# A change to a kernel

A Trainium2 kernel in raw Bass. Each change is traced through the code before it is run; then its result is given, and at the end why.

## The inputs

From the reference program:

~~~python
D_MODEL = 1024
BATCH = 1
SEQ = 256
DEPTH = 4
DEC_BATCH = 8
DEC_SEQ = 1
PAST_LEN = 256
PAGE_SIZE = 128
N_MIXERS = 3
N_LAYERS_A = (DEPTH + 2) // 3
N_LAYERS_B = (DEPTH + 1) // 3
N_LAYERS_C = DEPTH // 3
EPS = 1e-6
A_CHUNK = 128
A_HALF = 3 * D_MODEL
A_GROUPS = 8
A_GROUP_DIM = A_HALF // A_GROUPS
GLA_HEADS = 4
GLA_DK = D_MODEL // 2 // GLA_HEADS
GLA_DV = D_MODEL // GLA_HEADS
GLA_GATE_RANK = 16
GLA_GATE_NORM = 16.0
GLA_CHUNK = 64
GLA_PROJ = 2 * GLA_HEADS * GLA_DK + 2 * GLA_HEADS * GLA_DV + GLA_GATE_RANK
MOBA_HEADS = 16
MOBA_DH = D_MODEL // MOBA_HEADS
MOBA_BLOCK = 256
MOBA_TOPK = 3
MOBA_QBLK = 8
REL_BUCKETS = 32
REL_MAX_DIST = 128
D_FF = -(-8 * D_MODEL // (3 * 256)) * 256
kernel_name = "interleaved_sgu_gla_moba_decoder_step"
~~~

The reference program's inputs, by name, type and shape:

~~~text
x_prompt: float32 [1, 256, 1024]
x_sample: float32 [8, 1, 1024]
cache_k: float32 [1, 20, 128, 16, 64]
cache_v: float32 [1, 20, 128, 16, 64]
page_table: int32 [8, 2]
state_gla: float32 [1, 8, 4, 128, 256]
norm_mix: float32 [4, 1024]
norm_ffn: float32 [4, 1024]
norm_final: float32 [1024]
w_in_a: float32 [2, 1024, 6144]
ln_a_g: float32 [2, 3072]
ln_a_b: float32 [2, 3072]
w_s_a: float32 [2, 8, 128, 128]
b_s_a: float32 [2, 8, 128]
w_out_a: float32 [2, 3072, 1024]
w_in_b: float32 [1, 1024, 3088]
w_gate_b: float32 [1, 16, 512]
b_gate_b: float32 [1, 512]
gn_b: float32 [1, 256]
w_out_b: float32 [1, 1024, 1024]
w_in_c: float32 [1, 1024, 3072]
w_out_c: float32 [1, 1024, 1024]
rel_bias: float32 [32, 16]
w_up: float32 [4, 1024, 5632]
w_down: float32 [4, 2816, 1024]
~~~

## The kernel

This version passes the check below. Parts that the changes do not touch are left out, as marked.

~~~python
from contextlib import ExitStack
import concourse.bass as bass
from concourse import mybir
import numpy as np
F32 = mybir.dt.float32
F32R = mybir.dt.float32r
I32 = mybir.dt.int32
ALU = mybir.AluOpType
ACT = mybir.ActivationFunctionType
AX = mybir.AxisListType
P = 128
D = 1024
DC = D // P
SEQ = 256
# ... lines 15 to 19 left out
HALF = 3 * D
# ... lines 21 to 28 left out
MH, DH = 16, 64
NPAGES = 2
# ... lines 31 to 40 left out
SLOTS = 2
# ... lines 42 to 73 left out
    def did(self, instruction, name):
        assert self.names[self.at] == name, (self.names[self.at], name)
        self.at += 1
        instruction.then_inc(self.sem, 1)
# ... lines 78 to 101 left out
def build(nc, A):
    ph = make_plan()
    with ExitStack() as ctx:
# ... lines 105 to 107 left out
        ps = [allps[:, b, :] for b in range(8)]
# ... lines 109 to 111 left out
        def sb(name, shape, dt=F32):
            size = int(np.prod(shape[1:])) * 4
# ... lines 114 to 116 left out
        def over(name, host, offset, shape, dt=F32):
            start_of[name] = start_of[host] + offset
            return nc.alloc_sbuf_tensor_at(name, shape, dt, offset=start_of[host] + offset)
# ... lines 120 to 133 left out
        ones = sb("ones", [P, SEQ])
        ident = sb("ident", [P, P])
        halves = sb("halves", [P, 2])
        own = sb("own", [P, NSAMP])
# ... lines 138 to 141 left out
        table = sb("table", [1, NSAMP * NPAGES], I32)
# ... lines 143 to 152 left out
        acth = sb("acth", [P, HC, TOK], F32R)
        actl = sb("actl", [P, HC, TOK], F32R)
        feat = sb("feat", [P, HC, TOK])
        vt = sb("vt", [P, NBLK, HALF])
        vts = sb("vts", [NSAMP, HALF])
        assert top[0] <= 229344, top[0]
        TAIL = DC * TOK * 4
        xin = over("xin", "vt", 0, [P, NBLK + 1, D])
        col_rows = over("col_rows", "vt", 4 * 3 * D, [COLS, P])
        ln_rows = over("ln_rows", "vt", 4 * 3 * D + 512, [4 * HC, P])
        yout = over("yout", "acth", 0, [P, NBLK + 1, D])
        xs = over("xs", "feat", TAIL, [P, DC, TOK])
        x_sq = over("x_sq", "feat", 0, [P, DC, TOK])
        ws_nat = over("ws_nat", "acth", 0, [P, GROUPS, P])
        row_sum = over("row_sum", "acth", 4096, [P, GROUPS, P])
        ws_bias = over("ws_bias", "acth", 8192, [P, GROUPS, P])
        ln_shift = over("ln_shift", "actl", HC * (TOK - P) * 4, [P, HC, P])
# ... lines 170 to 182 left out
        v_tok = over("v_tok", "vt", 0, [P, NBLK, GH * DV])
        kd_tok = over("kd_tok", "vt", 12288, [P, NBLK, GH * DK])
        att = over("att", "vt", 16384, [P, GH, NBLK, P])
        att01 = over("att01", "vt", 20480, [P, GH, P])
        rr = over("rr", "vt", 22528, [P, GH, SEQ])
        lk = over("lk", "vt", 26624, [P, GH, SEQ])
        fade = over("fade", "vt", 30720, [P, GH * SEQ])
        ks = over("ks", "vt", 35840, [P, GH, NSAMP])
        ea = over("ea", "vt", 35968, [P, GH, NSAMP])
        v_rows = over("v_rows", "vt", 36096, [DC * NSAMP, P])
        v_flat = over("v_flat", "vt", 36608, [P, NSAMP, DC])
        states_up = over("states_up", "vt", 0, [P, NSAMP // 2, GH, DV])
        s_fin = over("s_fin", "vt", 16384, [P, GH, DV])
        v_row = over("v_row", "vt", 24576, [P, 2, D])
        v_scratch = nc.dram_tensor("sample_values", [NSAMP, D], F32)
        level_mask = over("level_mask", "gs", 0, [P, len(LEVELS), P], I32)
        o_sq = over("o_sq", "tbuf", 0, [P, DC, TOK])
        qz = over("qz", "acth", 0, [P, GH, NSAMP, 32])
        no_q = over("no_q", "acth", 4096, [P, P])
        loga = over("loga", "acth", TAIL, [P, GH, TOK])
        zt = over("zt", "acth", TAIL + 4224, [P, GH, TOK])
        one_step = over("one_step", "acth", TAIL + 8448, [P, GH, SEQ])
        rank_hi = over("rank_hi", "acth", TAIL + 12544, [P, DC, RANK], F32R)
        rank_lo = over("rank_lo", "acth", TAIL + 13056, [P, DC, RANK], F32R)
        gl = over("gl", "acth", TAIL + 13568, [RANK, TOK])
        states = over("states", "actl", TAIL, [P, NSAMP // 2, GH, DV])
        hstd = over("hstd", "actl", 2048, [P, TOK])
        hinv = over("hinv", "actl", 3104, [P, TOK])
        o_tok = over("o_tok", "actl", 4224, [P, DV])
        qk = over("qk", "actl", 5312, [P, GH, NSAMP])
        v_qk = over("v_qk", "actl", 5440, [P, DC, NSAMP])
        o_raw = over("o_raw", "actl", 5696, [P, DC, NSAMP])
        strip = over("strip", "acth", TAIL, [P, MH, 2 * P])
        tail_pages = over("tail_pages", "actl", TAIL, [P, 4, D])
        feat_pages = over("feat_pages", "feat", 2 * TAIL, [P, 2, D])
        q_row = over("q_row", "acth", 0, [P, 2, D])
        sel = over("sel", "tbuf", 0, [QROWS, NSAMP, P], F32R)
        q_split = over("q_split", "vts", 0, [QROWS, D], F32R)
        q_copies = over("q_copies", "gbuf", 0, [P, DC, QROWS // NSAMP, NSAMP])
        prod = over("prod", "actl", 0, [P, 2, D])
        relb = over("relb", "gs", 0, [BUCKETS, NSAMP, MH])
        of_strip = over("of_strip", "gs", 512, [BUCKETS, STRIP + 1])
        rows = over("rows", "gs", 2048, [MH, STRIP + 1])
        of_past = over("of_past", "sqsum", 0, [BUCKETS, SEQ + 1])
        sc = over("sc", "sq", 0, [P, NPAGES, P])
        logit = over("logit", "tbuf", 0, [P, 2, 2, 3 * P])
        prob_t = over("prob_t", "xl", 0, [P, 2, 2, 3 * P])
        slog = over("slog", "xl", 6144, [P, SEQ + 1])
        ext = over("ext", "xh", 0, [P, D])
        xh_page = over("xh_page", "xh", 0, [P, D])
        new_qk = over("new_qk", "xh", 4096, [P, DC, NSAMP])
        new_z = over("new_z", "xh", 4352, [P, NSAMP, DC, 2])
        new_own = over("new_own", "xh", 4864, [P, NSAMP])
        new_p = over("new_p", "xh", 4896, [NSAMP, P])
        sp_tok = over("sp_tok", "xh", 5408, [P, NPAGES, NSAMP, 2 * MH])
        scratch = nc.dram_tensor("bias_by_distance", [MH, STRIP + 1], F32)
        raw_landed = [sem(f"raw_landed{s}") for s in range(SLOTS)]
# ... lines 240 to 303 left out
        new_z_made = sem("new_z_made")
# ... lines 305 to 342 left out
        def stream(sp, name):
# ... lines 344 to 354 left out
            if name[0] == "out" and name[1] % 3:
# ... lines 356 to 358 left out
                else:
                    body(0, 0, lambda sp, n: sp_keys(sp, 3 * DC // 2 + n))
                    sp_pages(sp, NPG + 4, NPG + PAGE_SLOTS + 4)
                    sp_pages(sp, NPG + PAGE_SLOTS + 4, 2 * NPG)
# ... lines 363 to 392 left out
        def split_next(eng, name, i, t, half, last=False):
# ... lines 394 to 444 left out
            p0, t0 = at["piece"], at["tile"]
# ... lines 446 to 687 left out
        def scalar_setup(act):
            act.dma_start(ident[:, :], A["c_ident"]).then_inc(const_landed, 16)
            act.dma_start(halves[:, :], A["c_halves"]).then_inc(const_landed, 16)
            act.dma_start(own[:, :], A["c_own"]).then_inc(const_landed, 16)
# ... lines 692 to 694 left out
        def pe_load(pe):
            pe.wait_ge(const_landed, 64)
            pe.wait_ge(cols_landed, 80)
            pe.transpose(TURN[0][:, 0:COLS], col_rows[:, :], ident[0:COLS, 0:COLS]).then_inc(cols_turned, 1)
            pe.wait_ge(in_landed, 32)
            for m in range(DC):
# ... lines 701 to 704 left out
                pe.transpose(bank[:, SEQ:TOK], xin[0:NSAMP, NBLK, m * P:(m + 1) * P],
                             ident[0:NSAMP, 0:NSAMP]).then_inc(tile_made, 1)
# ... lines 707 to 709 left out
        def vector_load(dve):
            dve.memset(eps[:, :], EPS).then_inc(ones_done, 1)
            dve.memset(ones[:, :], 1.0).then_inc(ones_done, 1)
# ... lines 713 to 750 left out
        VS_GROUPS = 5
# ... lines 752 to 758 left out
        def pool_sgu(pool, layer):
            s = sgu_number(layer)
            at = ph[("in", layer)]
            pool.wait_ge(tile_made, 1) if layer == 0 else pool.wait_ge(mm_done, 2 * at["piece"])
# ... lines 763 to 771 left out
            for n, (lo, hi) in enumerate(VS_ROWS):
                sgu_s.wait(pool, (f"row{n}", s))
                pool.dma_start(rows[lo:hi, :], vs_row[0:hi - lo, n, :]).then_inc(vs_stored, 16)
        VS_ROWS = ((0, 5 * HC), (5 * HC, NSAMP * HC))
        def pe_sgu(pe, layer, new_norm):
# ... lines 777 to 796 left out
            for i in range(2 * HC):
# ... lines 798 to 815 left out
                if i == 8:
                    pe.wait_ge(ws_masked, s + 1)
                    pe.wait_ge(rms_done, new_norm + 1)
                    for g in range(GROUPS):
                        pe.transpose(W_BANKS[g // 4][:, (g % 4) * P:(g % 4 + 1) * P], ws_nat[:, g, :],
                                     ident[:, :]).then_inc(ws_turned, 1)
# ... lines 822 to 846 left out
        def vector_sgu(dve, layer):
# ... lines 848 to 850 left out
            did, wv, ws, wt = sgu_v.did, sgu_v.wait, sgu_s.wait, sgu_t.wait
# ... lines 852 to 910 left out
            def gate(c):
# ... lines 912 to 914 left out
                dve.tensor_tensor(u, u, prompt_cols(vt, c), ALU.mult).then_inc(gated, 1)
                if c % 4 == 3 and c < 4 * VS_GROUPS or c >= 4 * VS_GROUPS:
                    lo = c - 3 if c < 4 * VS_GROUPS else c
# ... lines 918 to 985 left out
        def scalar_sgu(act, layer):
# ... lines 987 to 993 left out
            def high(c):
# ... lines 995 to 998 left out
                act.activation(acth[:, c, :], feat[:, c, :], ACT.Copy).then_inc(ah_done, 1)
# ... lines 1000 to 1072 left out
        def pe_final(pe):
            pe.wait_ge(bank_read, LAST + 6)
            for c in range(DC):
                if c == 6:
# ... lines 1077 to 1079 left out
                    for b in range(NBLK + 1):
                        n, side = (P, slice(b * P, b * P + P)) if b < NBLK else (NSAMP, slice(SEQ, TOK))
                        pe.matmul(ps[2][0:n, b:b + 1], sqsum[:, side], ones[:, 0:1], start=True, stop=False,
                                  skip_group_check=True)
# ... lines 1084 to 1090 left out
                pe.transpose(ps[c // 4][0:NSAMP, side], xs[:, c, SEQ:TOK], ident[:, :]).then_inc(tile_made, 1)
# ... lines 1092 to 1165 left out
        def pe_gla_in(pe, new_norm):
            p0, t0, w = IN1["piece"], IN1["tile"], gla_v.wait
            for i in range(3 * DC):
# ... lines 1169 to 1194 left out
                if i == DC:
                    w(pe, "r0")
                    gla_s.wait(pe, "lk")
                    for h in HEADS:
                        for b in range(NBLK):
                            at = (h % 2) * SEQ + b * P
                            mm = pe.matmul(DIAGONAL[h // 2][:, at:at + P], lk[:, h, b * P:(b + 1) * P],
                                           feat[:, h, b * P:(b + 1) * P], start=True, stop=True,
                                           skip_group_check=True)
# ... lines 1204 to 1222 left out
        def level_scores(pe, n):
# ... lines 1224 to 1230 left out
            else:
                for h in HEADS:
                    for b in range(NBLK):
                        at = (h * NBLK + b) * P // 2
                        for k0 in range(0, P, max(2 * m, STRIPE)):
# ... lines 1236 to 1238 left out
                            mm = pe.matmul(SCORES[k0:k0 + keys, at + k0 // 2:at + (k0 + width) // 2]
                                           .rearrange("p (n m) -> p n m", m=m),
                                           lk[:, h, b * P + k0:b * P + k0 + keys], right, start=True, stop=True,
                                           skip_group_check=True, tile_position=(0, k0))
            gla_t.did(mm, f"lv{n}")
        def sample_output(pe, b):
            if b == 0:
                gla_v.wait(pe, "qz")
                pe.matmul(SAMPLE_O[:, 0:DV], no_q[:, :], ones[:, 0:DV], start=True, stop=False,
                          skip_group_check=True)
# ... lines 1249 to 1274 left out
        def prompt_output(pe, h):
# ... lines 1276 to 1279 left out
            if h == 3:
                gla_v.wait(pe, "os")
# ... lines 1282 to 1318 left out
        def vector_gla_in(dve):
            did, wv, ws, wt = gla_v.did, gla_v.wait, gla_s.wait, gla_t.wait
# ... lines 1321 to 1389 left out
        def first_level(dve):
            did, wv, ws = gla_v.did, gla_v.wait, gla_s.wait
# ... lines 1392 to 1409 left out
        def level(dve, n):
            did, wv, wt = gla_v.did, gla_v.wait, gla_t.wait
# ... lines 1412 to 1441 left out
        def sample_sum(dve):
            did, wv, wt = gla_v.did, gla_v.wait, gla_t.wait
# ... lines 1444 to 1467 left out
        def mixed_lo(dve, c, k):
            dve.wait_ge(ah_done, G0["act"] + c + k)
            dve.tensor_tensor(actl[:, c:c + k, :], feat[:, DC + c:DC + c + k, :],
                              acth[:, c:c + k, :].bitcast(F32), ALU.subtract).then_inc(al_done, k)
        def mixed_hi(act, name, c, k):
            gla_v.wait(act, name)
            act.activation(acth[:, c:c + k, :], feat[:, DC + c:DC + c + k, :], ACT.Copy).then_inc(ah_done, k)
        def scalar_gla_in(act):
            did, wv, ws, wt = gla_s.did, gla_v.wait, gla_s.wait, gla_t.wait
            p0, t0 = IN1["piece"], IN1["tile"]
# ... lines 1478 to 1481 left out
            for i in range(3 * DC):
# ... lines 1483 to 1486 left out
                if i == 3:
                    wv(act, "z3")
# ... lines 1489 to 1494 left out
                if i == 6:
                    wv(act, "loga")
# ... lines 1497 to 1499 left out
                if i == DC - 1:
                    act.wait_ge(bank_read, t0 + DC)
                    did(act.activation(lk[:, :, :], feat[:, GH:2 * GH, 0:SEQ], ACT.Copy), "lk")
                    did(act.activation(ks[:, :, :], feat[:, GH:2 * GH, SEQ:TOK], ACT.Copy), "ks")
                if DC <= i < 2 * DC:
                    c = i - DC
                    wt(act, f"tv{c}")
                    did(act.activation(v_tok[:, :, c * P:(c + 1) * P], TURN[c % 2][:, 0:SEQ]
                                       .rearrange("p (b t) -> p b t", b=NBLK), ACT.Copy), f"tv{c}")
                if i == 2 * DC - 1:
                    act.wait_ge(bank_read, t0 + 2 * DC)
                    did(act.activation(v_flat[:, :, :], feat[:, DC:2 * DC, SEQ:TOK]
                                       .rearrange("p c b -> p b c"), ACT.Copy), "vf")
                    wt(act, "so7")
                    did(act.activation(o_tok[:, :], SAMPLE_O[:, 0:DV], ACT.Copy), "otok")
                if i == 2 * DC:
                    wt(act, "ot")
                    did(act.activation(v_rows[:, :], SAMPLE_O[0:DC * NSAMP, VROW_AT:VROW_AT + P], ACT.Copy),
# ... lines 1518 to 1520 left out
                if i == 2 * DC + 1:
                    output_done(act, GH - 1)
                    wv(act, "os")
                    ws(act, "gain")
                    for e in range(2):
                        mm = act.activation(feat[:, DC + e:2 * DC:2, SEQ:TOK], o_raw[:, e:DC:2, :], ACT.Copy,
# ... lines 1527 to 1529 left out
                if i == 2 * DC + 2:
                    wt(act, "hs")
# ... lines 1532 to 1547 left out
        def output_done(act, h):
            gla_t.wait(act, f"o{h}")
            gla_s.wait(act, "gain")
            for e in range(2):
                mm = act.activation(feat[:, DC + 2 * h + e, 0:SEQ], OUTPUTS[h][:, e * SEQ:(e + 1) * SEQ],
                                    ACT.Copy, scale=small[:, 14 + e:15 + e])
# ... lines 1554 to 1557 left out
        def scalar_state(act, m):
            if m == 2:
                for b in range(NBLK):
                    gla_t.wait(act, f"kt{b}")
                    gla_s.did(act.activation(kd_tok[:, b, :], TURN[b][:, :], ACT.Copy), f"kt{b}")
            if m == 4:
                for e in range(2):
                    gla_t.wait(act, f"st{e}")
                    gla_s.did(act.activation(s_fin[:, 2 * e:2 * e + 2, :], (ps[7], ps[5])[e][:, :]
                                             .rearrange("p (h v) -> p h v", h=2), ACT.Copy), f"sf{e}")
        def scalar_sample(act, i, h):
            b = i - 1
            if 0 <= b < NSAMP:
                act.wait_ge(state_landed[b % 4], 16 * (2 + b // 4 + 1))
                state = states_up[:, b % 4, h, :]
                gla_s.did(act.activation(state, state, ACT.Copy, scale=ea[:, h, b:b + 1]), f"sm{b}_{h}")
# ... lines 1574 to 1593 left out
        def sp_raw_states(sp, piece):
            if piece == 5:
                sp.wait_ge(mm_done, 2 * IN1["piece"])
            for b in RAW_STATES.get(piece, ()):
# ... lines 1598 to 1606 left out
        def sp_load_value(sp, b):
            sp.dma_start(v_row[:, b % 2, :], v_scratch.ap()[b:b + 1, :].broadcast_to([P, D]))\
# ... lines 1609 to 1621 left out
                sp_load_sample(sp, piece - 2)
            b, odd = (piece - 8) // 2, piece % 2
            if 0 <= b < NSAMP and not odd:
                sp_store_sample(sp, b)
            if 0 <= b < 4 and odd:
                sp.wait_ge(state_stored[b], 16)
                sp_load_sample(sp, b + 4)
            if piece == 2 * NSAMP + 8:
                for slot in range(4):
                    sp.wait_ge(state_stored[slot], 32)
        M0, IN2 = ph[("mix", 2)], ph[("in", 2)]
        NPG = NSAMP * NPAGES
        MP = MH // 2
        moba_v = Steps(sem("moba_vector"),
# ... lines 1636 to 1666 stand in the diff
            if NPG + PAGE_SLOTS <= n < NPG + PAGE_SLOTS + 4:
                return (xh_page[:, :], prod[:, 1, :], vt[:, 0, D:2 * D], vt[:, 1, D:2 * D])[n % 4]
            n = n % (4 if n >= NPG + PAGE_SLOTS else PAGE_SLOTS)
            return vt[:, n, 0:D] if n < 2 else feat_pages[:, n - 2, :] if n < 4 else tail_pages[:, n - 4, :]
        def value_place(n):
            n -= NPG
            return n if n < PAGE_SLOTS + 4 else n % 4
        def page_of(n):
            if n < NPG:
                return n
            turn, group = (n - NPG) // 4, (n - NPG) % 4
            return NPAGES * (2 * group + turn // NPAGES) + turn % NPAGES
        def load_page(eng, n):
            page = page_of(n)
            cache = A["cache_k"] if n < NPG else A["cache_v"]
            number = eng.value_load(table[0:1, page:page + 1], min_val=0, max_val=NPOOL - 1)
            eng.dma_start(page_slot(n), cache[0][bass.ds(number, 1), :, :, :]
                          .rearrange("a p h d -> p (a h d)"))\
                .then_inc(keys_landed[n % PAGE_SLOTS] if n < NPG else values_landed[value_place(n)], 16)
# ... lines 1686 to 1688 left out
        def pool_moba(pool):
# ... lines 1690 to 1702 left out
            pool.dma_start(A["k_new_prompt"][0, 0].rearrange("(b p) h d -> p b (h d)", p=P),
                           vt[:, :, D:2 * D]).then_inc(k_stored, 16)
            store(pool, A["k_new_sample"][0].rearrange("b o h d -> (b o) (h d)"), vts[:, D:2 * D])
            pool.wait_ge(mm_done, 2 * ph[("out", 2)]["piece"])
            pool.memset(sp_tok[:, :, :, :], 0.0).then_inc(new_z_made, 1)
# ... lines 1708 to 1710 left out
            pool.tensor_tensor(new_z[:, :, :, :], new_qk[:, :, :].rearrange("p c b -> p b c").unsqueeze(3)
                               .broadcast_to([P, NSAMP, DC, 2]),
                               halves[:, :].unsqueeze(1).unsqueeze(1).broadcast_to([P, NSAMP, DC, 2]), ALU.mult)\
                .then_inc(new_z_made, 1)
            pool.wait_ge(unturned, 2 * (IN2["turn"] + 2 * DC))
            store(pool, A["v_new_prompt"][0, 0].rearrange("(b p) h d -> p b (h d)", p=P),
                  vt[:, :, 2 * D:3 * D])
            store(pool, A["v_new_sample"][0].rearrange("b o h d -> (b o) (h d)"), vts[:, 2 * D:3 * D])
# ... lines 1719 to 1729 left out
        def sp_pages(sp, first, last):
            for n in range(first, last):
                if n < NPG + PAGE_SLOTS:
                    sp.wait_ge(keys_multiplied, n - PAGE_SLOTS + 1)
                elif n == NPG + PAGE_SLOTS:
                    sp.wait_ge(mm_done, 2 * IN2["piece"] + 3 * DC)
                elif n == NPG + PAGE_SLOTS + 1:
                    sp.wait_ge(keys_summed, NPG)
                elif n < NPG + PAGE_SLOTS + 4:
# ... lines 1739 to 1745 left out
        LATE_SPLITS = {3 + n: (IN2["piece"] + 3 * DC // 2 + n // 2, n % 2) for n in range(2 * SLOTS)}
# ... lines 1747 to 1749 left out
        def pe_score(pe, k):
            for e in range(2):
                r = slice(DH * e, DH * e + DH)
                pe.matmul(SB[:, e, 0:SEQ], feat[r, k, P:SEQ], feat[r, DC + k, 0:SEQ],
                          start=True, stop=True, skip_group_check=True)
                mm = pe.matmul(SB[:, e, SEQ:SEQ + P], feat[r, k, 0:P], feat[r, DC + k, 0:P],
                               start=True, stop=True, skip_group_check=True)
            moba_t.did(mm, f"s{k}")
        def vector_logits(dve, k):
# ... lines 1759 to 1762 left out
            for n, (lo, hi) in enumerate(BLOCKS):
                for e in range(2):
                    moba_v.did(dve.tensor_tensor_reduce(
                        out=logit[:, i, e, lo:hi], in0=SB[:, e, lo:hi], in1=by_key(2 * k + e, hi - lo),
                        op0=ALU.add, op1=ALU.min, scale=-1.0, scalar=FAR,
                        accum_out=softs[:, i, 0, n, e:e + 1]), f"l{'ab'[n]}{k}_{e}")
        def scalar_exps(act, k):
            i = k % 2
            for n, (lo, hi) in enumerate(BLOCKS):
                for e in range(2):
                    moba_v.wait(act, f"l{'ab'[n]}{k}_{e}")
                    moba_s.did(act.activation(logit[:, i, e, lo:hi], logit[:, i, e, lo:hi], ACT.Exp,
# ... lines 1775 to 1777 left out
        def pe_heads(pe, new_norm):
            t0, p0, q0 = IN2["tile"], IN2["piece"], IN2["turn"]
            def turn(m):
# ... lines 1781 to 1787 left out
                for b in range(NBLK):
                    pe.transpose(out[:, b * P:(b + 1) * P], src[:, b * P:(b + 1) * P], ident[:, :])
                pe.transpose(out[0:NSAMP, SEQ:SEQ + P], src[:, SEQ:TOK], ident[:, :]).then_inc(turned, 1)
            for i in range(3 * DC):
# ... lines 1792 to 1805 left out
                if i == 5:
                    pe.wait_ge(rinv_done, IN2["norm"])
                    for b in range(NBLK + 1):
                        n = P if b < NBLK else NSAMP
                        mm = pe.matmul(TURN2[1][0:n, b:b + 1], rinv[:, b * P:b * P + n], ident[:, 0:1],
                                       start=True, stop=True, skip_group_check=True)
# ... lines 1812 to 1822 left out
                if i in SPREAD_AT:
# ... lines 1824 to 1827 left out
                    for e in range(2):
                        mm = pe.matmul(QB[:, e, :], sel[:, b, :], q_split[:, e * 512:(e + 1) * 512], start=True,
                                       stop=True, skip_group_check=True)
# ... lines 1831 to 1869 left out
        def key_scores(dve, n):
            b = n // NPAGES
            dve.wait_ge(keys_landed[n % PAGE_SLOTS], 16 * (n // PAGE_SLOTS + 1))
            dve.wait_ge(q_ready, b + 1)
            dve.tensor_tensor(prod[:, n % 2, :], page_slot(n), q_row[:, b % 2, :], ALU.mult)\
                .then_inc(keys_multiplied, 1)
            dve.wait_ge(keys_multiplied, n + 1)
            dve.tensor_reduce(sc[:, n % NPAGES, b * MH:(b + 1) * MH], prod[:, n % 2, :]
                              .rearrange("p (h d) -> p h d", h=MH), AX.X, ALU.add)\
                .then_inc(keys_summed, 1)
        def scalar_heads(act):
            p0, q0, t0 = IN2["piece"], IN2["turn"], IN2["tile"]
            def finish_turn(m):
                act.wait_ge(turned, q0 + m - DC + 1)
                bank, side = TURN2[m % 2], slice(m * P, (m + 1) * P)
                if m < 2 * DC:
                    act.activation(vt[:, :, side], bank[:, 0:SEQ].rearrange("p (b t) -> p b t", b=NBLK),
                                   ACT.Copy).then_inc(unturned, 1)
                    act.activation(vts[:, side], bank[0:NSAMP, SEQ:SEQ + P], ACT.Copy).then_inc(unturned, 1)
                    return
                for b in range(NBLK):
                    mm = act.activation(vt[:, b, side], bank[:, b * P:(b + 1) * P], ACT.Copy,
                                        scale=rinv_t[:, b:b + 1])
                mm.then_inc(unturned, 1)
                act.activation(vts[:, side], bank[0:NSAMP, SEQ:SEQ + P], ACT.Copy,
                               scale=rinv_t[0:NSAMP, NBLK:NBLK + 1]).then_inc(unturned, 1)
            scalar_rms(act, IN2["norm"] - 1)
            for i in range(3 * DC):
                p, half, slot = p0 + i // 2, i % 2, i // 2 % SLOTS
                if i == DC:
                    act.wait_ge(bank_read, t0 + DC)
                    act.activation(q_copies[:, :, :, :], feat[:, 0:DC, SEQ:TOK].unsqueeze(2)
                                   .broadcast_to([P, DC, QROWS // NSAMP, NSAMP]), ACT.Copy)\
# ... lines 1903 to 1907 left out
                if i == 6:
                    act.wait_ge(rinv_turned, 1)
                    act.activation(rinv_t[:, 0:NBLK], TURN2[1][:, 0:NBLK], ACT.Copy)
                    act.activation(rinv_t[0:NSAMP, NBLK:NBLK + 1], TURN2[1][0:NSAMP, NBLK:NBLK + 1], ACT.Copy)\
                        .then_inc(rinv_t_done, 1)
                    act.wait_ge(rinv_t_done, 1)
                if i == 4:
                    act.activation(sel[:, :, :], ident[0:QROWS, 0:NSAMP].unsqueeze(2)
                                   .broadcast_to([QROWS, NSAMP, P]), ACT.Copy).then_inc(sel_made, 1)
                    act.wait_ge(sel_made, 1)
                    act.activation(sel[LO_ROW:QROWS, :, :], ident[LO_ROW:QROWS, LO_ROW:QROWS].unsqueeze(2)
                                   .broadcast_to([NSAMP, NSAMP, P]), ACT.Copy).then_inc(sel_made, 1)
                if i == DC:
                    for e in range(2):
                        act.wait_ge(q_turned, 4 * e + 4)
                        act.activation(q_split[:, e * 4 * P:(e + 1) * 4 * P], QB[0:QROWS, e, :], ACT.Copy)\
                            .then_inc(q_copied, 1)
                if i >= 2 * DC:
# ... lines 1926 to 1928 left out
                    act.activation(gbuf[:, i % BANKS, :], ps[i % BANKS][:, 0:TOK], ACT.Copy)\
                        .then_inc(v_read, 1)
                if i in SPREAD_AT:
                    b = SPREAD_AT[i]
                    act.wait_ge(q_spread, b + 1)
                    need(act, keys_multiplied, NPAGES * (b - 1))
                    act.activation(q_row[:, b % 2, :], QB.rearrange("p e d -> p (e d)"), ACT.Copy)\
# ... lines 1936 to 1947 left out
        def pe_moba(pe):
            did, wv, ws = moba_t.did, moba_v.wait, moba_s.wait
            def sample_values(r):
                if r == 0:
                    pe.wait_ge(v_read, DC)
                    wv(pe, "np")
                    ws(pe, "spt1")
                    for e in range(2):
                        pe.matmul(ACC[:, e, :], new_p[:, :],
                                  vts[:, 2 * D + e * 512:2 * D + (e + 1) * 512], start=True,
                                  stop=False, skip_group_check=True)
                for e in range(2):
                    for g in range(4):
                        n = NPG + 4 * r + g
                        b, pg = page_of(n) // NPAGES, page_of(n) % NPAGES
                        if e == 0:
                            pe.wait_ge(values_landed[value_place(n)], 16 * (r // 3 + 1))
                        q = slice(32 * g, 32 * g + 32)
                        mm = pe.matmul(ACC[q, e, :], sp_tok[:, pg, b, :],
                                       page_slot(n)[:, e * 512:(e + 1) * 512],
                                       start=False, stop=(r == 3), skip_group_check=True,
                                       tile_position=(0, 32 * g))
                did(mm, f"pv{r}")
            for k in range(MP + 2):
                if 1 <= k < MP - 1:
                    wv(pe, f"lb{k}_1")
                    pe_score(pe, k + 1)
                if k == 0:
# ... lines 1976 to 1982 stand in the diff
                                       own[:, :], start=True, stop=True, skip_group_check=True)
                    did(mm, "os")
                if 1 <= k <= MP:
                    g = k - 1
                    wv(pe, f"nb{g}")
                    if g:
                        ws(pe, f"pt{g - 1}")
                    for e in range(2):
                        for t in range(3):
# ... lines 1992 to 2016 stand in the diff
                        pr = prob_t[:, g % 2, e, :]
                        pe.matmul(out[r, 0:P], v[0], pr[:, SEQ:SEQ + P], start=True,
                                  stop=True, skip_group_check=True)
                        pe.matmul(out[r, P:SEQ], v[0], pr[:, 0:P], start=True, stop=False,
                                  skip_group_check=True)
                        mm = pe.matmul(out[r, P:SEQ], v[1], pr[:, P:SEQ], start=False,
# ... lines 2023 to 2028 stand in the diff
                                          slog[:, pg * P:(pg + 1) * P], ident[:, :])
                    did(mm, "spt")
                    wv(pe, "own")
                    did(pe.transpose(MISC[0:NSAMP, 384:512], new_own[:, :], ident[:, :]), "pnt")
        def vector_moba(dve):
            did, wt, ws = moba_v.did, moba_t.wait, moba_s.wait
# ... lines 2035 to 2041 stand in the diff
                if 1 <= k <= MP:
                    g, i = k - 1, (k - 1) % 2
                    ws(dve, f"eb{g}_1")
                    did(dve.reciprocal(softs[:, i, 2, :, :], softs[:, i, 1, :, :]), f"ri{g}")
                    moba_v.wait(dve, f"ri{g}")
                    for n, (lo, hi) in enumerate(BLOCKS):
# ... lines 2048 to 2056 stand in the diff
                    did(dve.tensor_scalar(slog[:, :], slog[:, :], small[:, 2:3], None, ALU.mult),
                        "spn")
# ... lines 2059 to 2076 stand in the diff
                                          head_of[:, :].unsqueeze(2).broadcast_to([P, MH, DH]), ALU.mult),
                        "ext")
            dve.wait_ge(ah_done, M0["act"] + DC)
            dve.tensor_tensor(actl[:, 0:DC, SEQ:TOK], OS[:, 0:DC * NSAMP]
# ... lines 2081 to 2102 stand in the diff
                if 1 <= k <= MP:
                    g = k - 1
                    wt(act, f"t{g}")
                    if g >= 2:
                        wt(act, f"o{g - 2}")
                    did(act.activation(prob_t[:, g % 2, :, :], TB[:, :, 0:3 * P], ACT.Copy), f"pt{g}")
# ... lines 2109 to 2115 stand in the diff
                            sp_tok[:, :, e::2, MH * e:MH * e + MH],
                            MISC[:, 0:SEQ].rearrange("p (g b e h) -> p g b e h", g=NPAGES, e=2, h=MH)
                            [:, :, :, e, :], ACT.Copy), f"spt{e}")
        block = ctx.enter_context(nc.Block())
        @block.sync
        def _(sp):
            sp_input(sp)
            for layer in range(DEPTH):
                for kind in ("in", "out", "up", "down"):
                    stream(sp, (kind, layer))
            sp_final(sp)
        @block.gpsimd
        def _(pool):
            pool_setup(pool)
# ... lines 2130 to 2195 left out
def _constants():
    s, t = np.arange(P)[:, None], np.arange(P)[None, :]
    masks = [(s // (2 * m) == t // (2 * m)) & (s % (2 * m) < m) & (t % (2 * m) >= m)
             for m in LEVELS[1:]] + [s == t]
    def buckets(dist):
        exact = BUCKETS // 2
        far = np.maximum(dist, exact).astype(np.float32)
        large = exact + (np.log(far / exact) / np.float32(np.log(MAXDIST / exact))
                         * (BUCKETS - exact)).astype(np.int32)
        bucket = np.where(dist < exact, dist, np.minimum(large, BUCKETS - 1))
        return (np.arange(BUCKETS)[:, None] == bucket[None]) & (dist >= 0)[None]
    f = np.float32
    return {
        "c_ident": np.eye(P, dtype=f),
        "c_halves": (np.arange(P)[:, None] // DH == np.arange(2)[None]).astype(f),
        "c_own": (np.arange(P)[:, None] // MH == np.arange(NSAMP)[None]).astype(f),
        "c_head_of": (np.arange(P)[:, None] % MH == np.arange(MH)[None]).astype(f),
        "c_masks": np.stack(masks, 1).astype(np.int32),
        "c_of_strip": buckets(np.arange(STRIP) - (P - 1)).astype(f),
        "c_of_past": buckets(SEQ - np.arange(SEQ + 1)).astype(f),
# ... lines 2216 to 2220 left out
_OUTS = [("y_prompt", (1, SEQ, D)), ("y_sample", (NSAMP, 1, D)),
# ... lines 2222 to 2225 left out
def kernel(**inputs):
# ... lines 2227 to 2230 left out
    for name, a in [(n, inputs[n]) for n in _INS] + list(_constants().items()):
        a = np.ascontiguousarray(a)
# ... lines 2233 to 2240 left out
~~~

## The check

Each version is built for the chip and then run in the instruction-level simulator with its race detector on. The run must end, and the outputs must be finite and agree with the reference within bounds. A version can fail by a data race, a semaphore race, a deadlock, NaN or inf, wrong values, a read of memory that it has not written, or a refusal by the build. The simulator fills memory that was never written with NaN and refuses most reads of bytes that still belong to an earlier tile.

## Change 1, to the kernel above

~~~diff
--- before.py
+++ after.py
@@ -1636,31 +1636,31 @@
                        ["rows", "rowneg"]
                        + [n for k in range(MP + 2) for n in (
                            ([f"l{n}{k}_{e}" for n in "ab" for e in range(2)] if k < MP else [])
-                           + (["smx"] if k == 2 else [])
+                           + (["smx"] if k == 3 else [])
                            + ([f"ri{k - 1}", f"na{k - 1}", f"nb{k - 1}"] if 1 <= k <= MP else [])
-                           + {2: ["sri", "spn", "own"], 3: ["np"]}.get(k, [])
+                           + {3: ["sri", "spn", "own"], 4: ["np"]}.get(k, [])
                            + ([f"lo{k - 3}"] if k >= 3 else [])
-                           + (["ext"] if k == MP - 1 else []))])
+                           + (["ext"] if k == MP else []))])
         moba_s = Steps(sem("moba_scalar"),
                        [n for k in range(MP + 3) for n in (
                            ([f"hi{k - 3}"] if k >= 3 else [])
                            + ([f"{n}{k}_{e}" for n in ("ea", "eb") for e in range(2)] if k < MP else [])
-                           + (["sex"] if k == 2 else [])
+                           + (["sex"] if k == 3 else [])
                            + ([f"pt{k - 1}"] if 1 <= k <= MP else [])
-                           + (["spt0", "spt1"] if k == 2 else []))])
+                           + (["spt0", "spt1"] if k == 3 else []))])
         moba_t = Steps(sem("moba_tensor"),
                        ["rows", "s0"] + [n for k in range(MP + 2) for n in (
                            ([f"s{k + 1}"] if k + 1 < MP else [])
-                           + {0: ["bs"], MP: ["os"]}.get(k, [])
+                           + {0: ["bs"], MP + 1: ["os"]}.get(k, [])
                            + ([f"t{k - 1}"] if 1 <= k <= MP else [])
-                           + (["zn", "sct"] if k == 1 else [])
-                           + ([f"pv{k - 3}"] if 3 <= k < 7 else [])
+                           + ([f"pv{k - 4}"] if 4 <= k < 8 else [])
                            + ([f"o{k - 2}"] if k >= 2 else [])
-                           + (["spt", "pnt"] if k == 2 else []))])
+                           + {2: ["zn", "sct"], 3: ["spt", "pnt"]}.get(k, []))])
         keys_multiplied = sem("keys_multiplied")
         keys_summed = sem("keys_summed")
         SB, ACC, MISC, TB = allps[:, 0:2, :], allps[:, 2:4, :], ps[4], allps[:, 6:8, :]
-        OB = [ps[5][:, 0:SEQ], ps[4][:, 0:SEQ]]
+        OB = [ps[4 if g % 2 and g >= 3 else 5][:, 0:SEQ] for g in range(MP)]
+        OB_BEFORE = {1: 0, 2: 1, **{g: g - 2 for g in range(4, MP)}}
         OS = ps[3]
         BLOCKS = ((0, SEQ), (SEQ, SEQ + P))
         def page_slot(n):
@@ -1976,7 +1976,7 @@
                     pe.wait_ge(unturned, 2 * (IN2["turn"] + 2 * DC - 1))
                     did(pe.matmul(MISC[:, 0:SEQ + 1], relb[:, :, :].rearrange("p b h -> p (b h)"),
                                   of_past[:, :], start=True, stop=False, skip_group_check=True), "bs")
-                if k == MP:
+                if k == MP + 1:
                     wv(pe, "ext")
                     for c in range(DC):
                         mm = pe.matmul(OS[:, c * NSAMP:(c + 1) * NSAMP], ext[:, c * P:(c + 1) * P],
@@ -1992,25 +1992,16 @@
                             mm = pe.transpose(TB[:, e, t * P:(t + 1) * P],
                                               logit[:, g % 2, e, t * P:(t + 1) * P], ident[:, :])
                     did(mm, f"t{g}")
-                if k == 1:
-                    pe.wait_ge(new_z_made, 2)
-                    did(pe.matmul(MISC[:, SEQ:SEQ + 1], new_z[:, :, :, :].rearrange("p b c e -> p (b c e)"),
-                                  ones[:, 0:1], start=False, stop=True, skip_group_check=True), "zn")
-                    pe.wait_ge(keys_summed, NPG)
-                    for pg in range(NPAGES):
-                        mm = pe.matmul(MISC[:, pg * P:(pg + 1) * P], sc[:, pg, :], ident[:, :],
-                                       start=False, stop=True, skip_group_check=True)
-                    did(mm, "sct")
-                if 3 <= k < 7:
-                    sample_values(k - 3)
+                if 4 <= k < 8:
+                    sample_values(k - 4)
                 if 2 <= k < MP + 2:
                     g = k - 2
                     ws(pe, f"pt{g}")
                     if g == 0:
                         pe.wait_ge(unturned, 2 * (IN2["turn"] + 2 * DC))
-                    if g >= 2:
-                        wv(pe, f"lo{g - 2}")
-                    out = OB[g % 2]
+                    if g in OB_BEFORE:
+                        wv(pe, f"lo{OB_BEFORE[g]}")
+                    out = OB[g]
                     for e in range(2):
                         h, r = 2 * g + e, slice(DH * e, DH * e + DH)
                         v = [vt[:, b, 2 * D + h * DH:2 * D + (h + 1) * DH] for b in range(NBLK)]
@@ -2023,6 +2014,15 @@
                                        stop=True, skip_group_check=True)
                     did(mm, f"o{g}")
                 if k == 2:
+                    pe.wait_ge(new_z_made, 2)
+                    did(pe.matmul(MISC[:, SEQ:SEQ + 1], new_z[:, :, :, :].rearrange("p b c e -> p (b c e)"),
+                                  ones[:, 0:1], start=False, stop=True, skip_group_check=True), "zn")
+                    pe.wait_ge(keys_summed, NPG)
+                    for pg in range(NPAGES):
+                        mm = pe.matmul(MISC[:, pg * P:(pg + 1) * P], sc[:, pg, :], ident[:, :],
+                                       start=False, stop=True, skip_group_check=True)
+                    did(mm, "sct")
+                if k == 3:
                     wv(pe, "spn")
                     for pg in range(NPAGES):
                         mm = pe.transpose(MISC[:, pg * P:(pg + 1) * P],
@@ -2035,7 +2035,7 @@
             for k in range(MP + 3):
                 if 1 <= k < MP:
                     vector_logits(dve, k)
-                if k == 2:
+                if k == 3:
                     wt(dve, "sct")
                     did(dve.tensor_reduce(small[:, 0:1], MISC[:, 0:SEQ + 1], AX.X, ALU.max, negate=True),
                         "smx")
@@ -2048,9 +2048,9 @@
                         inverse = softs[:, i, 2, n, :].unsqueeze(2).broadcast_to([P, 2, hi - lo])
                         did(dve.tensor_tensor(logit[:, i, :, lo:hi], logit[:, i, :, lo:hi], inverse,
                                               ALU.mult), f"n{'ab'[n]}{g}")
-                if k == 1:
+                if k == 2:
                     key_scores(dve, NPG - 1)
-                if k == 2:
+                if k == 3:
                     ws(dve, "sex")
                     did(dve.reciprocal(small[:, 2:3], small[:, 1:2]), "sri")
                     moba_v.wait(dve, "sri")
@@ -2059,18 +2059,18 @@
                     moba_v.wait(dve, "spn")
                     did(dve.tensor_scalar(new_own[:, :], own[:, :], slog[:, SEQ:SEQ + 1], None,
                                           ALU.mult), "own")
-                if k == 3:
+                if k == 4:
                     ws(dve, "spt1")
                     did(dve.tensor_copy(new_p[:, :], MISC[0:NSAMP, 384:512]), "np")
                 if 3 <= k < MP + 2:
                     c = k - 3
                     ws(dve, f"hi{c}")
-                    did(dve.tensor_tensor(actl[:, c, 0:SEQ], OB[c % 2], acth[:, c, 0:SEQ].bitcast(F32),
+                    did(dve.tensor_tensor(actl[:, c, 0:SEQ], OB[c], acth[:, c, 0:SEQ].bitcast(F32),
                                           ALU.subtract), f"lo{c}")
-                if k in LATE_SPLITS:
-                    piece, half = LATE_SPLITS[k]
+                if k - 1 in LATE_SPLITS:
+                    piece, half = LATE_SPLITS[k - 1]
                     split_lo(dve, 2 * piece + half + 1, piece % SLOTS, half, KC)
-                if k == MP - 1:
+                if k == MP:
                     wt(dve, "pv3")
                     did(dve.tensor_tensor(ext[:, :].rearrange("p (h d) -> p h d", h=MH),
                                           ACC[:, :, :].rearrange("p e (h d) -> p (e h) d", d=DH),
@@ -2081,22 +2081,22 @@
                               .rearrange("p (c b) -> p c b", c=DC),
                               acth[:, 0:DC, SEQ:TOK].bitcast(F32), ALU.subtract).then_inc(al_done, DC - 1)
             ws(dve, f"hi{DC - 1}")
-            dve.tensor_tensor(actl[:, DC - 1, 0:SEQ], OB[(DC - 1) % 2], acth[:, DC - 1, 0:SEQ].bitcast(F32),
+            dve.tensor_tensor(actl[:, DC - 1, 0:SEQ], OB[DC - 1], acth[:, DC - 1, 0:SEQ].bitcast(F32),
                               ALU.subtract).then_inc(al_done, 1)
         def scalar_moba(act):
             did, wt, wv = moba_s.did, moba_t.wait, moba_v.wait
             for k in range(MP + 3):
+                if k >= 3:
+                    c = k - 3
+                    wt(act, f"o{c}")
+                    did(act.activation(acth[:, c, 0:SEQ], OB[c], ACT.Copy), f"hi{c}")
                 if k == MP + 1:
                     wt(act, "os")
                     act.activation(acth[:, 0:DC, SEQ:TOK], OS[:, 0:DC * NSAMP]
                                    .rearrange("p (c b) -> p c b", c=DC), ACT.Copy).then_inc(ah_done, DC)
-                if k >= 3:
-                    c = k - 3
-                    wt(act, f"o{c}")
-                    did(act.activation(acth[:, c, 0:SEQ], OB[c % 2], ACT.Copy), f"hi{c}")
                 if 1 <= k < MP:
                     scalar_exps(act, k)
-                if k == 2:
+                if k == 3:
                     wv(act, "smx")
                     did(act.activation(slog[:, :], MISC[:, 0:SEQ + 1], ACT.Exp, bias=small[:, 0:1],
                                        accum_out=small[:, 1:2]), "sex")
@@ -2109,7 +2109,7 @@
                 if k in LATE_SPLITS:
                     piece, half = LATE_SPLITS[k]
                     split_hi(act, 16 * (piece // 2 + 1), 2 * (piece - SLOTS) + half + 1, piece % SLOTS, half, KC)
-                if k == 2:
+                if k == 3:
                     wt(act, "pnt")
                     for e in range(2):
                         did(act.activation(
~~~

### Trace

**Step 1, the hunks in order.**
- Hunk 1: in the `moba_v`, `moba_s` and `moba_t` name lists, `smx`, `sri/spn/own`, `sex`, `spt0/spt1` and `spt/pnt` move to k=3, `np` to 4, `zn/sct` to 2 (after `o`), `pv{k-4}` to k=4..7, `ext` to MP=8, `os` to 9. `OB` becomes a list of eight. `OB_BEFORE` is new.
- Hunk 2: `os` matmul moves to k=MP+1.
- Hunk 3: PE block `zn/sct` is removed at k=1, `sample_values` runs at 4..7, and the output bank and its wait change.
- Hunk 4: `zn/sct` is added at k=2, and the `spt/pnt` block moves to 3.
- Hunks 5 to 7, Vector: `smx` at 3, `key_scores(NPG - 1)` at 2, `sri/spn/own` at 3, `np` at 4, `lo` reads `OB[c]`, `split_lo` one k later, `ext` at 8.
- Hunks 8 and 9: the tail `lo7`; Scalar runs `hi` first, with `sex` and `spt` at 3.

**Step 2, do the name lists match the issue order?**
- Vector k=3: logits 3, `smx`, `ri2 na2 nb2`, `sri spn own`, `lo0`. The list agrees.
- Vector k=4: `ri3..nb3`, `np`, `lo1`. It agrees. At k=8 the order is `ri7..nb7`, `lo5`, `ext`, also as listed.
- PE k=2: `s3`, `t1`, `o0`, `zn`, `sct`. k=3: `s4`, `t2`, `o1`, `spt`, `pnt`. k=4: `s5`, `t3`, `pv0`, `o2`. k=9: `os`, then `o7`. All agree.
- Scalar k=3: `hi0`, `ea/eb`, `sex`, `pt2`, `spt0/1`. Agrees. The `os` copy is not a named step, so its order against `hi6` is free.
The asserts in `did` are met on the printed lines.

**Step 3, banks of OB.** g=0,1,2,4,6 use bank 5; g=3,5,7 use bank 4. `OB_BEFORE` gives 1:lo0, 2:lo1, 4:lo2, 5:lo3, 6:lo4, 7:lo5. Each `lo` follows its `hi`, so both readers of the bank are finished. What protects `o3`, the first output in bank 4, which is MISC? Its other readers are `smx`, `sex`, `spt0/1` and `np`. PE at k=4 runs `wv(pe, "np")` and `ws(pe, "spt1")` in `sample_values(0)`, before `o3` at k=5. Those waits close it.

**Step 4, MISC contents.** `bs` starts the region at k=0. `zn` and `sct` accumulate with `start=False` at k=2, and no other listed write touches bank 4 between, since `o0` is in bank 5. The k=3 transposes wait for `spn`, which follows `sex`, the last read of the scores. The accumulation is intact.

**Step 5, can k=3 deadlock?** PE `o1` waits `lo0`. Vector reaches `lo0` after `sex`; Scalar reaches `sex` after `hi0` (needs `o0`, PE k=2), `lb3_1` and `smx` (needs `sct`, PE k=2). None needs PE at or after `o1`. Scalar `pt2` needs `t2`, issued before `o1`. At k=4, `np` needs `spt1`, which needs `pnt` of PE k=3; PE `o2` then needs `lo1`, whose `hi1` needs `o1`. No cycle. For the pages, `key_scores(NPG - 1)` at Vector k=2 raises `keys_multiplied` to 16 with nothing from PE k=4, so `values_landed` can follow.

**Step 6, the ACC and OS banks.** `pv3` is PE k=7; `ext` at Vector k=8 waits for it. `os` writes bank 3 at PE k=9 after `wv(pe, "ext")`. Scalar's copy at k=9 follows `os`. `ext` overlays `xh_page`, last read by `pv2`, which precedes `pv3` on PE; the Trainium skill's TensorE page says matmuls start and complete in program order. Ordered.

**Step 7, pages that sit on activation storage.** `sample_values` moved one turn against `o` and `lo`. Where do its pages lie? With NPG=16 and `PAGE_SLOTS`=8 (key slots 0,1 in vt, 2,3 in feat, 4..7 in tail), r=2 reads n=24..27, which are `xh_page`, `prod[:, 1, :]`, and two `vt` slices. So n=25 is in `prod` slot 1. `prod = over("prod", "actl", 0, [P, 2, D])` puts slot 1 at bytes 4096..8191 of `actl`.
One `actl` channel is TOK*4 = 264*4 = 1056 bytes. `lo{c}` writes `actl[:, c, 0:SEQ]`:
- c=0: 0..1023; c=1: 1056..2079; c=2: 2112..3135. None reaches slot 1.
- c=3: 3168..4191. It overlaps 4096..4191, the page's columns 0..23.
- c=4: 4224..5247, wholly inside slot 1.

**Step 8, is `lo3` ordered after `pv2`?** `lo3` is Vector k=6 and waits `hi3`; `hi3` is the first action of Scalar k=6 and waits `o3`; `o3` is PE k=5. In the old order `pv2` was at PE k=5 and issued before `o3`, so this chain protected the page. Now `pv2` is at PE k=6, after `s7` and `t5`, thus after `o3`.
Another path could still close it:
- Vector k=6 before `lo3` runs logits 6 (scores from `s6`, PE k=5) and `ri5/na5/nb5` after `eb5_1` (Scalar k=5). Part of `vector_logits` is left out, but the natural reuse wait for its logit slot is `t4`, PE k=5.
- Scalar through k=5 waits `t4` and `o2`, both PE k=5 or earlier, and `split_hi` waits concern weight pieces.
- PE `t5` waits `nb5`, which Vector issues immediately before `lo3`; `pv2` is queued behind `t5`. Vector can therefore write `lo3` while PE is still on `t5` or `pv2`.
No printed wait from Vector or Scalar k=6 reaches `pv2`.

**Step 9, does the read really touch those bytes?** In `pv2`, e=0, g=1 the moving operand is `page_slot(n)[:, e * 512:(e + 1) * 512]`, columns 0..511, which includes 0..23. All 128 partitions are written by `lo3`. The overlap is 96 bytes in every partition. The DMA filling slot 1 has no printed order against `lo3` either: its wait is `keys_summed` 16, and only PE waits on `values_landed`.

**Step 10, the neighbours.** `lo4` waits `hi4`, then `o4` at PE k=6, which follows `pv2`; it is safe, so the hole is only channel 3. The last `key_scores` uses `prod` slot 1 at Vector k=2, before page 25 is issued. `q_row` slot 1 is read there too, and `hi3` onward comes after `sct`, which waited `keys_summed`. `split_lo` for key 3 is at Vector k=4 and follows its Scalar half at k=3; the inner waits are left out.

**Step 11, weighing.** Names, banks and the deadlock check hold. The unordered pair is Vector's `lo3` write to `actl` bytes 4096..4191 against PE's `pv2` read of value page 25 in the same bytes. It should be reported as a data race ahead of any value comparison; an actual overwrite would also spoil the sample attention values.

Verdict before the run: it fails with a data race (chance of passing: 6 in 100).

### Result

The version failed with a data race.

~~~text
RaceCondition: Single-core race (core 0)
WRITE(actl_83) without proper synchronization with prior op READ(prod_148) which is PE instruction #6914, but this WRITE is only synchronized with PE instructions through #6902.
Prior Instruction I-10100 :  PE Matmult wait:S[values_landed9]>=16 out=[dt.float32@banks_set+132096:[[4096, 32], [1, 512]]] in=[dt.float32@prod_148_set+1024:[[2048, 128], [1, 512]], dt.float32@sp_tok_163_set+96:[[512, 128], [1, 32]]] start_tensor_calc=False stop_tensor_calc=False tile_size=(128, 32) tile_position=(0, 32) 
Current Instruction I-16121 : DVE TensorTensor wait:S[moba_scalar]>=36 out=[dt.float32r@actl_83_set+792:[[6336, 128], [1, 256]]] in=[dt.float32@banks_set+2048:[[4096, 128], [1, 256]], dt.float32@acth_82_set+792:[[6336, 128], [1, 256]]] op=AluOpType.subtract  update:S[moba_vector]++1
~~~

## Trying a fix

Steps 7 and 8 found this fault: PE #6914 is `pv2` reading page 25 in `prod`; the DVE write at `actl` element 792 (3 * 264) is `lo3`, synchronized only through PE #6902. Its `moba_scalar` wait gives `hi3`, hence `o3`, now issued before `pv2`.

~~~diff
--- before.py
+++ after.py
@@ -2066,4 +2066,6 @@
                     c = k - 3
                     ws(dve, f"hi{c}")
+                    if c == 3:
+                        wt(dve, "pv2")
                     did(dve.tensor_tensor(actl[:, c, 0:SEQ], OB[c], acth[:, c, 0:SEQ].bitcast(F32),
                                           ALU.subtract), f"lo{c}")
~~~

Vector now waits for `pv2` before `lo3`, and `pv2` has itself waited for page 25, so read and DMA are both ordered. No cycle shows: `s7` needs `lb6_1`, `t5` needs `nb5`, both issued before `lo3`, and `o4` is queued behind `pv2`. `lo4` follows in Vector order. The name lists keep their order. The remaining risk is a second fault at k=7 or later, or in left-out page waits, which the first run never reached. Chance of passing: 87 in 100.

The patched version passed the check.

The pass confirms that waiting for `pv2` before `lo3` removes the race without a deadlock; the patched version was not run on a chip. It cures the fault and keeps the whole change. It gives up the overlap of `lo3`, and of Vector's work behind it, with `t5` and `pv2`. No other printed place needs mending. The forecast's "never reached" is too wide for the page waits: the message gives the read of page 25, with its wait on `values_landed9`, as the prior operation, so the waits in front of that page's load had been passed in the first run.

## Why change 1 failed

Bytes that two views share need order between a read through one and a write through the other. Before the change, `pv2` stood at PE k=5 ahead of `o3`, so the release of `lo3` through `hi3` protected the page as well.

A chip could be harmed: the Trainium skill's architecture page calls unsynchronized access to the same memory by two engines a real hazard. Chip run: not run.

The trace in hindsight. The forecast was right. Steps 7 to 9 decided it and hold. Step 7 took `PAGE_SLOTS`=8 without a printed definition, and NPG=16 from the printed `NPG = NSAMP * NPAGES` with the definition of `NSAMP` left out; `values_landed9` on the `prod` read agrees with both. Step 8 guessed at left-out lines of `vector_logits` ("the natural reuse wait"); the message settles that doubt, since the write is synchronized with PE only through #6902. Step 10's claim that channel 4 is safe is not tested by the patched version, whose wait before `lo3` also covers `lo4`, which follows in Vector order.

To carry over. When a read on one engine is moved past the instruction whose completion releases another engine's writes, list every buffer laid over the written bytes, compute the ranges channel by channel, and check that the release still follows the moved read, or that another wait orders the write after it.
